# A change to a kernel

A Trainium2 kernel in raw Bass. Each change is traced through the code before it is run; then its result is given, and at the end why.

## The inputs

From the reference program:

~~~python
D_MODEL = 1024
BATCH = 1
SEQ = 256
DEPTH = 1
HEAD_DIM = 64
NSA_HEADS = 8
NSA_KV_GROUPS = 2
NSA_HPG = NSA_HEADS // NSA_KV_GROUPS
NSA_WIDTH = NSA_HEADS * HEAD_DIM
NSA_KV_COLS = NSA_KV_GROUPS * HEAD_DIM
FOX_HEADS = 8
FOX_WIDTH = FOX_HEADS * HEAD_DIM
CMP_BLOCK = 32
CMP_STRIDE = 16
CMP_HIDDEN = 256
SEL_BLOCK = 64
SEL_TOPN = 16
SEL_Q_BLOCK = 32
WINDOW = 512
Q_BLOCK = 128
N_EXPERTS = 32
TOP_K = 4
D_FF = D_MODEL
SWIGLU_LIMIT = 7.0
SWIGLU_ALPHA = 1.702
RMS_EPS = 1e-6
NEG_INF = -1e30
FORCED_SCORE = 1e9
S1 = NSA_WIDTH
S2 = S1 + 6 * NSA_KV_COLS
S3 = S2 + 3 * NSA_HEADS
S4 = S3 + 3 * FOX_WIDTH
S5 = S4 + FOX_HEADS
D_IN = S5 + 2 * D_MODEL
kernel_name = 'hybrid_nsa_fox_moe_block'
~~~

The reference program's inputs, by name, type and shape:

~~~text
x: float32 [1, 256, 1024]
g_attn: float32 [1, 1024]
w_in: float32 [1, 1024, 4896]
qn_nsa: float32 [1, 64]
kn_cmp: float32 [1, 64]
kn_sel: float32 [1, 64]
kn_win: float32 [1, 64]
pos_cmp_k: float32 [1, 32, 64]
w_ck1: float32 [1, 2048, 256]
b_ck1: float32 [1, 256]
w_ck2: float32 [1, 256, 64]
b_ck2: float32 [1, 64]
pos_cmp_v: float32 [1, 32, 64]
w_cv1: float32 [1, 2048, 256]
b_cv1: float32 [1, 256]
w_cv2: float32 [1, 256, 64]
b_cv2: float32 [1, 64]
b_nsa_gate: float32 [1, 24]
qn_fox: float32 [1, 64]
kn_fox: float32 [1, 64]
b_forget: float32 [1, 8]
w_up_nsa: float32 [1, 512, 1024]
w_up_fox: float32 [1, 512, 1024]
b_merge: float32 [1, 2048]
w_out: float32 [1, 1024, 1024]
g_mlp: float32 [1, 1024]
w_router: float32 [1, 1024, 32]
b_router: float32 [1, 32]
w_e_gate: float32 [1, 32, 1024, 1024]
b_e_gate: float32 [1, 32, 1024]
w_e_up: float32 [1, 32, 1024, 1024]
b_e_up: float32 [1, 32, 1024]
w_e_down: float32 [1, 32, 1024, 1024]
b_e_down: float32 [1, 32, 1024]
~~~

## The kernel

This version passes the check below. Parts that the changes do not touch are left out, as marked.

~~~python
import itertools
from contextlib import ExitStack
import concourse.bass as bass
from concourse import mybir
ALU = mybir.AluOpType
ACT = mybir.ActivationFunctionType
F32 = mybir.dt.float32
F32R = mybir.dt.float32r
I32 = mybir.dt.int32
AX = mybir.AxisListType
P = 128
T = 256
NT = T // P
# ... lines 14 to 16 left out
DE = DH + 1
# ... lines 18 to 20 left out
NC = 16
CMP_BLOCK, CMP_STRIDE = 32, 16
E = 32
C = 64
ROUNDS = T // C
# ... lines 26 to 32 left out
EX_SLOTS = 2 * len(PAIR_ORDER)
IN_HEADS = EX_SLOTS
STEPS = 4
BIASED = 16
SLOPES = [2.0 ** (-8.0 * (h + 1) / HN) for h in range(HN)]
# ... lines 38 to 46 left out
def build(nc, a, out):
    with ExitStack() as ctx:
        def sb(name, shape, dt=F32):
            return ctx.enter_context(nc.sbuf_tensor(name, shape, dt))
        def sem(name):
            return ctx.enter_context(nc.semaphore(name))
        banks = [ctx.enter_context(nc.psum_tensor(f"bank{i}", [P, 512], F32)) for i in range(4)]
        bank45 = ctx.enter_context(nc.psum_tensor("bank45", [P, 2, 512], F32))
        bank67 = ctx.enter_context(nc.psum_tensor("bank67", [P, 2, 512], F32))
        PJ = [banks[0], banks[1]]
# ... lines 57 to 65 stand in the diff
        LOGITS = [banks[0], banks[2]]
        LAST_TURN = [TB[0], banks[2]]
        with ExitStack() as parts:
            w_hi, w_lo = (parts.enter_context(nc.sbuf_tensor(n, [P, KD, 512], F32R)) for n in ("w_hi", "w_lo"))
            hT_hi, hT_lo = (parts.enter_context(nc.sbuf_tensor(n, [P, KD, T], F32R)) for n in ("hT_hi", "hT_lo"))
        ring = sb("ring", [P, EX_SLOTS, 4096])
        with ExitStack() as parts:
            xT_hi, xT_lo = (parts.enter_context(nc.sbuf_tensor(n, [P, KD, T], F32R)) for n in ("xT_hi", "xT_lo"))
        spare = sb("spare", [P, 2, 4096])
        x = sb("x", [P, NT, D])
        with ExitStack() as parts:
            oT_hi = parts.enter_context(nc.sbuf_tensor("oT_hi", [P, 4, 2, T], F32R))
        xn = sb("xn", [P, NT, D])
        rows = ring[:, 7, :]
        with ExitStack() as parts:
            oT_lo = parts.enter_context(nc.sbuf_tensor("oT_lo", [P, 4, 2, T], F32R))
        with ExitStack() as parts:
            parts.enter_context(nc.sbuf_tensor("expert_rows", [P, 1536], F32))
            bias_parts = parts.enter_context(nc.sbuf_tensor("bias_parts", [P, 2, 512], F32R))
            parts.enter_context(nc.sbuf_tensor("expert_values", [P, 2048], F32))
            y_hi = parts.enter_context(nc.sbuf_tensor("y_hi", [P, 512], F32R))
        OT_PLACE = (0, 3, 1, 2)
        heads = sb("heads", [P, 7200])
        hT = heads[:, 4096:6144].rearrange("p (k t) -> p k t", t=T)
        e_bias = heads[:, 2048:3072].rearrange("p (m n) -> p m n", m=2)
        late = ring[:, 6, :]
# ... lines 92 to 98 stand in the diff
        w_c2 = late[:, 1024:1280].rearrange("p (v c n) -> p v c n", v=2, c=2)
        w_r_wide = sb("w_r", [P, KD * E + P - E])
        w_r = w_r_wide[:, 0:KD * E].rearrange("p (k e) -> p k e", e=E)
        ident = sb("ident", [P, P])
        causal = sb("causal", [P, T])
        upto = sb("upto", [P, P])
        before = upto
# ... lines 106 to 109 left out
        slot_no = sb("slot_no", [P, C])
# ... lines 111 to 116 left out
        e_sel = sb("e_sel", [P, 2, 2 * C], F32R)
# ... lines 118 to 143 left out
        def hb(off, n=512):
            return heads[:, off:off + n]
# ... lines 146 to 148 left out
        e_g, e_sig, kept_0, e_h = (hb(2560 + 512 * i) for i in range(4))
# ... lines 150 to 160 left out
        def sm_(n, shape=None, **kw):
# ... lines 162 to 164 left out
            return v.rearrange(shape, **kw) if shape else v
# ... lines 166 to 181 left out
        slot_w = sm_(2)
# ... lines 183 to 193 left out
        cpT = work[:, 1280:1536].rearrange("p (t q) -> p t q", t=NT)
        tmp_up = work[:, 0:T]
        equal = work[:, 256:320].rearrange("p (t e) -> p t e", t=NT)
        count = work[:, 320:384].rearrange("p (t e) -> p t e", t=NT)
        chosen = work[:, 384:448].rearrange("p (t e) -> p t e", t=NT)
# ... lines 199 to 205 stand in the diff
        xT_in = [sem(f"xT_piece_in{i}") for i in range(len(X_PIECES))]
        vec_in, small_in, ebias_in, bdown_in, out_sent = map(sem, (
            "vec_in", "small_in", "ebias_in", "bdown_in", "out_sent"))
        w_c2_in, w_r_in = map(sem, ("w_c2_in", "w_r_in"))
        kv_in = [sem(f"kv_piece_in{i}" + ("_then_down_in_front" if i < 2 else "")) for i in range(4)]
        diag_made, r_spread, h_scaled, hn_hi_made, hn_lo_made = map(sem, (
            "diag_made", "r_spread", "h_scaled", "hn_hi_made", "hn_lo_made"))
        ring_in = [sem(f"ring_in{i}") for i in range(EX_SLOTS)] + [sem("in_heads")]
# ... lines 214 to 246 left out
        hotw_made, hotw_turned, hotT_made = sem("hotw_made"), sem("hotw_turned"), sem("hotT_made")
        half_done = {m: sem(f"expert_{m}_half_done") for m in ("gate", "up", "down")}
        mat_done = {m: sem(f"expert_{m}_done") for m in ("gate", "up", "down")}
        g_made, sig_made, up_read, eh_made, eh_turned, ehT_made = map(sem, (
            "g_made", "sig_made", "up_read", "eh_made", "eh_turned", "ehT_made"))
        y_kept, spread_done, added, rows_added = map(sem, (
            "y_kept", "spread_done", "added", "rows_added"))
# ... lines 254 to 262 stand in the diff
            + [([k[:, t] for t in range(NT)], kT, gain_of(row)) for k, kT, row in ((ks_tok, ksT, R_KS), (kw_tok, kwT, R_KW))]
        N_WIDE = len(WIDE)
        UNITS = [(fk_tok, fkT, 2 * i, gain_of(R_KF)) for i in range(4)] \
            + [(fq_tok, fqT, 2 * i, scaled[:, 20:21]) for i in range(4)]
# ... lines 267 to 273 left out
        block = ctx.enter_context(nc.Block())
# ... lines 275 to 278 left out
        slot_of = {name: RING[i % len(RING)] for i, name in enumerate(in_ring)}
        slot_of["cv1"] = IN_HEADS
        flat, view, arrives, n_in = {}, {}, {}, [0] * (EX_SLOTS + 1)
        for name, k, n in BLOCKS:
            s = slot_of[name]
            place = heads if s == IN_HEADS else ring[:, s, :]
# ... lines 285 to 324 left out
        def keep_low(eng, vec, j, made):
            eng.wait_ge(hi_made, j + 1)
            for w, (k, n) in split_piece(j)[0]:
                last = vec.tensor_tensor(w_lo[:, k, n], w, w_hi[:, k, n], ALU.subtract)
            last.then_inc(made, 1)
        def wait_block(eng, name):
            s, v = arrives[name]
            eng.wait_ge(ring_in[s], v)
        def place_of(m, u):
            return {"gate": 3 * u - 1, "up": 3 * u + 1, "down": 3 * u + 3}[m]
        FIRST_PLACE = {("gate", 0): 1, ("up", 0): 2, ("gate", 1): 3, ("down", 0): 4, ("up", 1): 5, ("gate", 2): 6,
                       ("down", 1): 7, ("up", 2): 8, ("down", 2): 9, ("up", 3): 10}
        IN_SPARE = ("gate", STEPS - 1)
        LAST_PLACE = {("up", STEPS - 1): 9, ("down", STEPS - 2): 10, ("down", STEPS - 1): 11}
# ... lines 339 to 342 left out
        def adds(n):
            if n == 0:
                return 0, 0
            if n == FIRST_PLACE["down", 0]:
                return 32, 32
            return 16, 16 if n < BY_HALVES or n % 3 == 0 else 0
        PER_GROUP = (48, 16)
        def count_at(n, h, base, in_last=False):
# ... lines 351 to 353 left out
            landed = n_in[slots_of(n)[h]] + sum(adds(i)[h] for i in range(n % 4, until + 1, 4)) - PER_GROUP[h]
            if in_last:
                landed += 16 * (n // 4 + 1 + (n % 4 == 3) - (h == 1 and n % 4 in (1, 3)))
            return landed + base * (PER_GROUP[h] // STEPS)
        FIRST_USED = [("gate", 0), ("up", 0), ("gate", 1)]
        INTO_USED = [("up", 0, 1), ("gate", 0, 2), ("up", 1, 1)]
# ... lines 360 to 374 stand in the diff
                sp.dma_start(x[:, t, :], a["x"][0, P * t:P * t + P, :]).then_inc(x_in[t], 16)
            def load_kv(i):
                k0, k1 = KV_PIECES[i]
                sp.dma_start(flat["kv"][:, 512 * k0:512 * k1],
                             a["w_kv"][P * 512 * k0:P * 512 * k1].rearrange("(p n) -> p n", p=P)).then_inc(
                                 (kv_in + [ring_in[slot_of["kv"]]])[i], 16)
# ... lines 381 to 384 left out
            def load(name):
                sp.dma_start(flat[name], a["w_" + name]).then_inc(ring_in[slot_of[name]], 16)
# ... lines 387 to 401 left out
            def source(m, h, e):
                src = a[ex_src[m]][bass.ds(e, 1)] if not isinstance(e, int) else a[ex_src[m]][e:e + 1]
                return src.rearrange("o p n -> p (o n)")[:, 4096 * h:4096 * h + 4096]
            def load_half(m, h, e, n):
                s = slots_of(n)[h]
                sp.dma_start(ring[:, s, :], source(m, h, e)).then_inc(ring_in[s], 16)
            def load_matrix(m, e, n):
# ... lines 409 to 411 left out
                sp.dma_start(ring[:, s:s + 2, :].rearrange("p s n -> p (s n)"), src).then_inc(ring_in[s], 16)
            def load_part(m, h, e, n, i):
                s = slots_of(n)[h]
                part = slice(2048 * i, 2048 * i + 2048)
# ... lines 416 to 424 stand in the diff
                    load_part("down", h, 0, FIRST_PLACE["down", 0], 0)
                for h in range(2):
                    sp.wait_ge(out_done, 2)
                    load_part("down", h, 0, FIRST_PLACE["down", 0], 1)
            def load_as_used(i):
# ... lines 430 to 435 left out
                sp.dma_start(ring[:, s, 2048:4096], source(m, h, e)[:, 2048:4096]).then_inc(second_in[i], 16)
# ... lines 437 to 439 left out
            def first_experts():
                def as_freed(m, e, of, done):
                    for h in range(2):
                        sp.wait_ge((half_done, mat_done)[h][of], done)
# ... lines 444 to 464 left out
                sp.wait_ge(mat_done["down"], 2)
# ... lines 466 to 469 left out
                sp.wait_ge(mat_done["down"], 3)
                load_matrix("up", STEPS, place_of("up", STEPS))
            def expert_body(base, u, last=False):
# ... lines 473 to 475 left out
                if last:
# ... lines 477 to 481 left out
                    if ends:
# ... lines 483 to 487 left out
                        sp.dma_start(ring[:, s, 0:1024 * 3], source("up", 1, E - 1)[:, 0:1024 * 3]).then_inc(ring_in[s], 16)
                        for h in range(2):
                            sp.wait_ge((half_done, mat_done)[h]["down"], prev)
                            s = slots_of(LAST_PLACE["down", u - 1])[h]
                            for i in range(2):
                                part = slice(2048 * i, 2048 * i + 2048)
                                sp.dma_start(ring[:, s, part], source("down", h, e_before)[:, part]).then_inc((ring_in[s], prev_in[h])[i], 16)
# ... lines 495 to 498 left out
                    for h in range(2):
                        sp.wait_ge((half_done, mat_done)[h]["down"], prev)
# ... lines 501 to 509 left out
                sp.wait_ge(mat_done["down"], now)
                load_matrix("up", e_next, place_of("up", u + 1))
            for name, _, _ in BLOCKS:
# ... lines 513 to 518 left out
                elif name == "out1":
                    sp.wait_ge(o_done, 2)
                    for half in range(2):
                        o = 1024 * 3 + 512 * half
                        sp.dma_start(kept_row[half], source("up", 1, E - 1)[:, o:o + 512]).then_inc(kept_in, 16)
# ... lines 524 to 537 left out
            total = sp.value_load(total_i[0:1, 0:1], min_val=E, max_val=ROUNDS * E)
            last_step = sp.value_load(total_i[0:1, 1:2], min_val=E - 1, max_val=ROUNDS * E - 1)
            more = sp.value_load(total_i[0:1, 2:3], min_val=0, max_val=ROUNDS * E - E)
            last_base = sp.snap(sp.to_reg(more + (E - STEPS)), min_val=E - STEPS, max_val=ROUNDS * E - STEPS)
            with sp.If(total > E):
                with sp.Fori(E - STEPS, last_base, STEPS) as base:
                    for u in range(STEPS):
                        expert_body(base, u)
            for u in range(1, STEPS):
                expert_body(last_base, u, True)
# ... lines 548 to 556 stand in the diff
            def step(ins):
                n[0] += 1
                ins.then_inc(pool_step, 1)
                pool.wait_ge(pool_step, n[0])
            step(nc.gpsimd.memset(minus_half, -0.5))
            step(nc.gpsimd.memset(ident[:, :], 0.0))
            nc.gpsimd.affine_select(out=ident[:, :], in_=ident[:, :], compare_op=ALU.not_equal, fill=1.0,
# ... lines 564 to 573 left out
            nc.gpsimd.iota(slot_no[:, :], pattern=[[1, C]], base=0, channel_multiplier=0,
                           allow_small_or_imprecise_dtypes=True)
            nc.gpsimd.iota(round_off[:, :], pattern=[[-C, ROUNDS]], base=-1, channel_multiplier=0,
# ... lines 577 to 588 left out
            def invert():
# ... lines 590 to 592 left out
                nc.gpsimd.tensor_tensor(r, r, minus_half[0:r.shape[0], 0:r.shape[1]], ALU.pow).then_inc(inv_made, 1)
# ... lines 594 to 606 left out
                nc.gpsimd.memset(slopes[:, h:h + 1], SLOPES[h])
            nc.gpsimd.memset(fq_tok[:, :, :, DH:DE], 1.0 / SCALE).then_inc(consts_made, 1)
            for _ in range(N_INV - NT):
                invert()
            for j in LOW_BY_GPSIMD:
# ... lines 612 to 622 stand in the diff
            def step(ins):
                n[0] += 1
                ins.then_inc(a_step, 1)
                act.wait_ge(a_step, n[0])
            def square_rows(t, squares):
# ... lines 628 to 630 left out
            def keep_high(j):
                parts, names = split_piece(j)
                for name in names:
                    wait_block(act, name)
                for w, (k, n) in parts:
                    last = nc.scalar.activation(w_hi[:, k, n], w, ACT.Copy)
                last.then_inc(hi_made, 1)
            def keep_high_x(k):
                act.wait_ge(xT_in[(0, 0, 1, 1, 2, 2, 2, 2)[k]], 16)
                nc.scalar.activation(xT_hi[:, k, :], hT[:, k, :], ACT.Copy, scale=gain_of(R_GA + k)).then_inc(hT_hi_made, 1)
            def keep_high_lead(k):
                act.wait_ge(kv_in[(0, 1, 2, 2, 3, 3)[k]], 16)
                nc.scalar.activation(w_hi[:, k, :], view["kv"][:, k, :], ACT.Copy).then_inc(hi_made, 1)
# ... lines 644 to 650 left out
            def keep_high_normed(i):
                act.wait_ge(h_scaled, i + 1)
                ks = slice(2 * i, 2 * i + 2)
                nc.scalar.activation(hT_hi[:, ks, :], hT[:, ks, :], ACT.Copy).then_inc(hn_hi_made, 1)
            def two(ap):
                return ap.unsqueeze(2).to_broadcast([P, G, 2, DH])
            def keep_unit_a(n):
                act.wait_ge(turned, n + 1)
                if n < N_WIDE:
                    _, dst, gain = WIDE[n]
                    ins = nc.scalar.activation(dst, TB[0][:, 0:T], ACT.Copy, scale=gain)
                else:
                    _, dst, h0, gain = UNITS[n - N_WIDE]
                    ins = nc.scalar.activation(dst[:, h0:h0 + 2, :], TB[0][0:DE, :].rearrange("p (h t) -> p h t", h=2), ACT.Copy,
                                               scale=gain[0:DE, :])
                ins.then_inc(kept_a, 1)
# ... lines 667 to 681 left out
            for i in range(12):
# ... lines 683 to 696 left out
                if b == 0:
# ... lines 698 to 701 left out
                    nc.scalar.activation(sq[i % 2][:, 0:P], ps[:, 256:384], ACT.Square, scale=r).then_inc(proj_read_a, 1)
                elif b == 1:
                    nc.scalar.activation(vw[:, t], ps[:, 128:256].rearrange("p (g d) -> p g d", g=G), ACT.Copy, scale=r)
                    nc.scalar.activation(sq[i % 2][:, 0:P], ps[:, 0:128], ACT.Square, scale=r).then_inc(proj_read_a, 1)
                    if t == 1:
                        act.wait_ge(gates_kept, 2)
                        nc.scalar.activation(gate[:, :, :], gates[:, :, 0:24], ACT.Tanh, scale=0.5).then_inc(gates_tanh, 1)
                        nc.scalar.activation(fa[:, :, :], gates[:, :, 24:32], ACT.Abs).then_inc(f_abs, 1)
                        act.wait_ge(f_abs, 1)
                        nc.scalar.activation(fb[:, :, :], fa[:, :, :], ACT.Exp, scale=-1.0).then_inc(f_exp, 1)
                        act.wait_ge(f_exp, 1)
                        nc.scalar.activation(fa[:, :, :], fb[:, :, :], ACT.Ln, bias=1.0).then_inc(f_ln, 1)
                elif b == 5:
                    nc.scalar.activation(fv[:, t], ps[:, :].rearrange("p (h d) -> p h d", h=HF), ACT.Copy, scale=r).then_inc(proj_read_a, 1)
                else:
                    nc.scalar.activation(sq[i % 2], ps[:, :], ACT.Square, scale=r).then_inc(proj_read_a, 1)
                if i == 7:
                    act.wait_ge(hid_in, 1)
                    nc.scalar.activation(hid_b, hid_b, ACT.Tanh, scale=0.7978845608028654).then_inc(hid_tanh, 1)
# ... lines 721 to 741 left out
            def keep_high_o(mix):
                act.wait_ge(o_done, mix + 1)
                for j in range(2):
                    nc.scalar.activation(oT_hi[:, OT_PLACE[2 * mix + j]], OB[j].rearrange("p (k t) -> p k t", k=2),
                                         ACT.Copy).then_inc(oT_hi_made, 1)
# ... lines 747 to 760 left out
            act.dma_start(b_down, a["b_e_down"][0]).then_inc(bdown_in, 16)
            for c in range(KD):
# ... lines 763 to 765 left out
                nc.scalar.activation(yT_hi[:, c, :], LIFT[c][:, 0:T], ACT.Copy).then_inc(yT_hi_made, 1)
            for kk in range(4, KD):
                act.wait_ge(out_used, kk - 3)
                keep_high(OUT + kk)
                if kk == 5:
                    act.wait_ge(ebias_in, 16)
                    nc.scalar.activation(bias_hi, e_bias[:, :, :], ACT.Copy).then_inc(bias_hi_made, 1)
            for t in range(NT):
# ... lines 774 to 777 left out
                nc.scalar.activation(xn[:, t, :].rearrange("q (h k p) -> q h p k", h=2, p=P),
                                            x[:, t, :].rearrange("q (h p k) -> q h p k", h=2, p=P),
                                            ACT.Copy, scale=rr[:, t:t + 1]).then_inc(xn_ready, 1)
            act.wait_ge(lg_moved, 1)
            nc.scalar.activation(lg[:, :, :], lg[:, :, :], ACT.Exp).then_inc(lg_exp, 1)
            def keep_y(done):
                act.wait_ge(slot_w_made, done)
                act.wait_ge(mat_done["down"], done)
                nc.scalar.activation(y_hi[:, :], banks[3][:, :], ACT.Copy, scale=slot_w[:, 0:1]).then_inc(y_kept, 1)
            def expert(it, first, ends=False):
                act.wait_ge(g_made, it + 1)
                nc.scalar.activation(e_sig, e_g, ACT.Sigmoid, scale=SWISH).then_inc(sig_made, 1)
# ... lines 790 to 793 left out
            total = act.value_load(total_i[0:1, 0:1], min_val=E, max_val=ROUNDS * E)
# ... lines 795 to 797 left out
            last_base = act.snap(act.to_reg(more + (E - STEPS)), min_val=E - STEPS, max_val=ROUNDS * E - STEPS)
            with act.Fori(STEPS, last_base, STEPS) as base:
                for u in range(STEPS):
                    expert(base + u, False)
# ... lines 802 to 816 stand in the diff
            def step(ins):
                n[0] += 1
                ins.then_inc(v_step, 1)
                dve.wait_ge(v_step, n[0])
# ... lines 821 to 830 left out
            def keep_low_x(k):
                dve.wait_ge(hT_hi_made, k + 1)
                nc.vector.scalar_tensor_tensor(out=xT_lo[:, k, :], in0=hT[:, k, :], scalar=gain_of(R_GA + k), in1=xT_hi[:, k, :],
                                               op0=ALU.mult, op1=ALU.subtract).then_inc(hT_lo_made, 1)
# ... lines 835 to 853 left out
            def keep_low_normed(i):
                dve.wait_ge(hn_hi_made, i + 1)
                ks = slice(2 * i, 2 * i + 2)
                nc.vector.tensor_tensor(hT_lo[:, ks, :], hT[:, ks, :], hT_hi[:, ks, :], ALU.subtract).then_inc(hn_lo_made, 1)
# ... lines 858 to 885 left out
            def make_blocks(v):
                dve.wait_ge(kv_turned, v + 1)
                tb = TB[v].rearrange("p (g t) -> p g t", g=G)
                for par in range(2):
                    lo = 64 * par
                    for half in range(2):
# ... lines 892 to 895 left out
                        dst = blk[v][lo:lo + 64, 8 * half:8 * half + 8, :, 0:NC - 1].rearrange("p m g i -> p g i m")
# ... lines 897 to 908 left out
            nc.vector.tensor_tensor(fb[:, :, :], fa[:, :, :], gates[:, :, 24:32], ALU.subtract).then_inc(f_neg, 1)
# ... lines 910 to 946 left out
            def keep_unit(n):
                dve.wait_ge(turned, n + 1)
                if n < N_WIDE:
                    _, dst, gain = WIDE[n]
                    ins = nc.vector.tensor_scalar(dst, TB[1][:, 0:T], gain, None, ALU.mult)
                else:
                    _, dst, h0, gain = UNITS[n - N_WIDE]
                    ins = nc.vector.tensor_scalar(dst[:, h0:h0 + 2, :], TB[1][0:DE, :].rearrange("p (h t) -> p h t", h=2),
                                                  gain[0:DE, :], None, ALU.mult)
                ins.then_inc(kept_v, 1)
# ... lines 957 to 963 left out
            nc.vector.tensor_tensor(before[:, :], upto[:, :], ident[:, :], ALU.subtract).then_inc(order_made, 1)
            nc.vector.tensor_copy(fk_tok[:, :, :, DH], OB[0][:, 0:16].rearrange("p (t h) -> p t h", t=NT)).then_inc(f_placed, 1)
# ... lines 966 to 1008 left out
            nc.vector.tensor_tensor(c3, c3, col(csum, NC), ALU.subtract).then_inc(cs_max, 1)
# ... lines 1010 to 1025 left out
            def row_max(i, u):
                m = 2 * i + u
                mask, scale = causal, (-SLOPES[(i % 4) + 4 * u] if i < 8 else -1.0)
# ... lines 1029 to 1035 left out
            def keep_pT(m):
                dve.wait_ge(p_turned, m + 1)
                nc.vector.tensor_copy(prT[m % 2], TB[m % 2][:, 0:384]).then_inc(pT_made, 1)
# ... lines 1039 to 1051 left out
            def keep_low_o(mix):
                for j in range(2):
                    dve.wait_ge(oT_hi_made, 2 * mix + j + 1)
                    i = OT_PLACE[2 * mix + j]
                    nc.vector.tensor_tensor(oT_lo[:, i], OB[j].rearrange("p (k t) -> p k t", k=2),
                                            oT_hi[:, i], ALU.subtract).then_inc(oT_lo_made, 1)
# ... lines 1058 to 1072 left out
            def keep_low_y(c):
                dve.wait_ge(yT_hi_made, c + 1)
                nc.vector.tensor_tensor(yT_lo[:, c, :], LIFT[c][:, 0:T], yT_hi[:, c, :], ALU.subtract).then_inc(yT_lo_made, 1)
# ... lines 1076 to 1125 left out
            def choose(t):
# ... lines 1127 to 1137 left out
                nc.vector.tensor_tensor(chosen[:, t, :], above[:, t, :], count[:, t, :], ALU.add).then_inc(sel_made, 1)
# ... lines 1139 to 1145 left out
            def keep_first(half):
                for i in range(2):
                    dve.wait_ge(first_gathered, 2 * half + i + 1)
                    c = 4 * half + 2 * i
                    nc.vector.tensor_tensor((ex_lead[0], ex_tail)[half][:, 2 * i:2 * i + 2, :],
                                            FIRST_BANKS[2 * half + i][:, 0:2 * P].rearrange("p (k s) -> p k s", k=2),
                                            col(gain_m[:, c:c + 2], 2 * C), ALU.mult).then_inc(first_rows, 1)
# ... lines 1153 to 1159 left out
            nc.vector.tensor_tensor(lg[:, :, :], logits, top8[:, :, 0:1].to_broadcast([P, NT, E]), ALU.subtract).then_inc(lg_moved, 1)
# ... lines 1161 to 1187 left out
            def expert(it, u, first, ends=False):
                k = [0]
                def chain(ins):
                    k[0] += 1
                    ins.then_inc(v_loop_step, 1)
# ... lines 1193 to 1217 left out
                nc.vector.tensor_scalar(e_g, banks[1][:, :], LIMIT, None, ALU.min).then_inc(g_made, 1)
# ... lines 1219 to 1233 left out
                nc.vector.tensor_scalar(banks[2][:, :], banks[2][:, :], LIMIT, -LIMIT, ALU.min, ALU.max).then_inc(up_read, 1)
# ... lines 1235 to 1237 left out
                chain(nc.vector.scalar_tensor_tensor(out=e_g, in0=banks[2][:, :], scalar=1.0, in1=e_g, op0=ALU.add, op1=ALU.mult))
                nc.vector.tensor_tensor(e_h.rearrange("q (k p) -> q p k", k=4), e_g.rearrange("q (p k) -> q p k", k=4),
                                        e_sig.rearrange("q (p k) -> q p k", k=4), ALU.mult).then_inc(eh_made, 1)
                assert k[0] == CHAIN
            def keep_hot(done, dst, i):
                dve.wait_ge(hotw_turned, done)
                nc.vector.tensor_reduce(slot_w[:, i:i + 1], bank45[:, 1, 0:T], AX.X, ALU.add).then_inc(slot_w_made, 1)
                nc.vector.tensor_scalar(dst[:, :, :], bank45[:, 1, 0:T].rearrange("p (t q) -> p t q", t=NT), 0.0, None,
                                        ALU.is_gt).then_inc(hotT_made, 1)
            def keep_y_low(done):
                dve.wait_ge(y_kept, done)
                nc.vector.scalar_tensor_tensor(out=y_lo[:, :], in0=banks[3][:, :], scalar=slot_w[:, 0:1], in1=y_hi[:, :],
                                               op0=ALU.mult, op1=ALU.subtract).then_inc(y_lo_made, 1)
            def keep_hT(done):
                dve.wait_ge(eh_turned, done)
                nc.vector.tensor_copy(e_hT, bank45[:, 0, :].rearrange("p (k h s) -> p k h s", h=2, s=C)).then_inc(ehT_made, 1)
            def next_sel(it, u):
# ... lines 1255 to 1257 left out
                nc.vector.tensor_copy(e_sel[:, (u + 1) % 2, :].rearrange("p (h s) -> p h s", h=2),
                                      sel.to_broadcast([P, 2, C])).then_inc(sel_ready, 1)
            def keep_x(i, u):
                if u % 2 == 0:
                    dst, c = ex_tail, 4
                else:
                    dst, c = ex_lead[((u + 1) // 2) % 2], 0
                dve.wait_ge(gathered, i)
                nc.vector.tensor_tensor(dst, banks[0][:, :].rearrange("p (k s) -> p k s", s=2 * C),
                                        col(gain_m[:, c:c + 4], 2 * C), ALU.mult).then_inc(ex_made, 1)
            def add_rows(i):
# ... lines 1269 to 1276 stand in the diff
            expert(0, 0, True)
            dve.wait_ge(route_made, 1)
            total = dve.value_load(total_i[0:1, 0:1], min_val=E, max_val=ROUNDS * E)
            for u in range(1, STEPS):
                expert(u, u, False)
            more = dve.value_load(total_i[0:1, 2:3], min_val=0, max_val=ROUNDS * E - E)
            last_base = dve.snap(dve.to_reg(more + (E - STEPS)), min_val=E - STEPS, max_val=ROUNDS * E - STEPS)
            with dve.Fori(STEPS, last_base, STEPS) as base:
                for u in range(STEPS):
                    expert(base + u, u, False)
            for u in range(STEPS):
                expert(last_base + u, u, False, u == STEPS - 1)
            keep_hot(total, last_hotT, 1)
            for i in range(2):
                dve.wait_ge(eh_turned, total + i)
# ... lines 1292 to 1313 stand in the diff
            pe.wait_ge(consts_made, 1)
            for _ in range(12):
                mm(OB[0][:, 0:P], ident[:, :], ident[:, :], start=True, stop=True)
            def project(i, name, n, between={}):
# ... lines 1318 to 1322 left out
                b, q = i // 2, slice(P * t, P * t + P)
# ... lines 1324 to 1341 left out
            def rows_of(u):
                return slice(DH * u, DH * u + DH)
            def turn_heads(n):
# ... lines 1345 to 1349 left out
                else:
                    src, dst, h0, gain = UNITS[n - N_WIDE]
# ... lines 1352 to 1394 left out
            mm(OB[1][:, 0:T], ones[:, :], diag_r.rearrange("p t q -> p (t q)"), start=True, stop=True).then_inc(r_spread, 1)
# ... lines 1396 to 1409 left out
            nc.tensor.transpose(S[0][:, P:2 * P], hid_a, ident[:, :]).then_inc(hid_turned, 1)
# ... lines 1411 to 1414 left out
            mm(OB[0][:, 8:16], upto[:, :], fb[:, 1, :], start=False, stop=True).then_inc(f_summed, 1)
# ... lines 1416 to 1632 left out
            mm(TB[0][:, 0:E], before[:, :], chosen[:, 0, :], start=True, stop=True).then_inc(pos_done, 1)
# ... lines 1634 to 1638 left out
            mm(TB[1][:, 0:E], before[:, :], chosen[:, 1, :], start=False, stop=True).then_inc(pos_done, 1)
# ... lines 1640 to 1659 left out
            def product(m, h, bank, lhs, it, base, u, first=False, in_last=False, between=None):
                in_first = isinstance(base, int)
                n = FIRST_PLACE.get((m, u)) if in_first else place_of(m, u)
                if in_last:
                    n = LAST_PLACE.get((m, u), n)
                if in_first and (m, u) == IN_SPARE:
                    pe.wait_ge(spare_in, 16)
                    w = spare[:, h, :].rearrange("p (k n) -> p k n", k=4)
                else:
                    s = slots_of(n)[h]
                    halves = in_first or m == "down" or (in_last and n not in (-1, 1))
                    by = h if halves else 0
                    pe.wait_ge(ring_in[slots_of(n)[by]], count_at(n, by, base, in_last))
                    w = ring[:, s, :].rearrange("p (k n) -> p k n", k=4)
                if h == 0 and m != "down" and not (first and m == "gate"):
                    pe.wait_ge(sel_ready, it + 1)
                    mm(bank[:, :], e_sel[:, u % 2, :], bias_parts[:, (m == "up") * 1, :], start=True, stop=False)
                for k in range(4):
                    kk = 4 * h + k
                    if between and k == 2:
                        between()
                    if not first and isinstance(base, int) and k == 2 and (m, h, u) in INTO_USED:
                        pe.wait_ge(second_in[INTO_USED.index((m, h, u))], 16)
                    if in_last and (m, u, k) == ("down", STEPS - 2, 2):
                        pe.wait_ge(prev_in[h], 32)
                    if first and m == "gate":
                        pe.wait_ge(first_rows, kk // 2 + 1)
                    kept = in_last and u == STEPS - 1 and (m, kk) == ("up", KD - 1)
                    if kept:
                        pe.wait_ge(kept_in, 32)
                    for half in range(2):
                        last = mm(bank[C * half:C * half + C, :], lhs(kk), kept_row[half] if kept else w[:, k, 512 * half:512 * half + 512],
                                  start=(kk == 0 and m == "down"), stop=(kk == KD - 1))
                    if first and k == 1 and (m, h) != ("up", 1):
                        last.then_inc(quarter_done, 1)
                last.then_inc((half_done, mat_done)[h][m], 1)
            def scatter(i, t, biased_half=None):
                if biased_half == 0 and t == 0:
                    pe.wait_ge(combT_made, 1)
                    pe.wait_ge(bdown_in, 16)
                if t == 0:
                    pe.wait_ge(y_lo_made, i + 1)
                    pe.wait_ge(hotT_made, i + 1)
                    if not (isinstance(i, int) and i == 0):
                        pe.wait_ge(rows_added, i * 2)
                for h in range(2):
                    if t == 1:
                        pe.wait_ge(added, i * 2 + h + 1)
                    if h == biased_half:
                        mm(bank67[:, h, :], combT[:, t, :], b_down[:, 512 * h:512 * h + 512], start=True, stop=False)
                for h in range(2):
                    mm(bank67[:, h, :], hotT[C * h:C * h + C, t, :], y_hi[C * h:C * h + C, :], start=h != biased_half, stop=False)
                for h in range(2):
                    mm(bank67[:, h, :], hotT[C * h:C * h + C, t, :], y_lo[C * h:C * h + C, :], start=False, stop=True).then_inc(spread_done, 1)
# ... lines 1714 to 1718 left out
            def turn_hot(done):
                pe.wait_ge(hotw_made, done)
# ... lines 1721 to 1723 left out
            def turn_h(done):
                pe.wait_ge(eh_made, done)
# ... lines 1726 to 1735 left out
            def expert(base, u, in_last=False, biased=False):
# ... lines 1737 to 1750 left out
                pe.wait_ge(ehT_made, it)
# ... lines 1752 to 1766 left out
            total = pe.value_load(total_i[0:1, 0:1], min_val=E, max_val=ROUNDS * E)
            last_step = pe.value_load(total_i[0:1, 1:2], min_val=E - 1, max_val=ROUNDS * E - 1)
# ... lines 1769 to 1771 left out
            last_base = pe.snap(pe.to_reg(more + (E - STEPS)), min_val=E - STEPS, max_val=ROUNDS * E - STEPS)
# ... lines 1773 to 1778 left out
            with pe.Fori(BIASED + STEPS, last_base, STEPS) as base:
                for u in range(STEPS):
                    expert(base, u)
            for u in range(STEPS - 1):
                expert(last_base, u, True)
            u = STEPS - 1
            it = last_base + u
            LAST_ORDER = [(m, h, back) for m, back in (("gate", 0), ("up", 0), ("down", 1)) for h in range(2)]
            def last_piece(i):
                m, h, back = LAST_ORDER[i]
                bank, rows = {"gate": (banks[1], x_of(u)), "up": (banks[2], x_of(u)), "down": (banks[3], h_of)}[m]
                product(m, h, bank, rows, it - back if back else it, last_base, u - back, False, True)
            pe.wait_ge(g_made, it)
            last_piece(0)
            turn_h(it)
            turn_hot(it)
            for i in range(1, 4):
                last_piece(i)
# ... lines 1797 to 1809 stand in the diff
                w_last.append((slots_of(n)[h], count_at(n, h, last_base, True)))
            def last_product(h, k, c):
                w = ring[:, w_last[h][0], :].rearrange("p (k n) -> p k n", k=4)
                for half in range(2):
                    o = 512 * half + 256 * c
                    last = mm(LAST_DOWN[c][C * half:C * half + C, 256 * c:256 * c + 256], last_hT[:, k, h, :], w[:, k, o:o + 256],
                              start=(h == 0 and k == 0), stop=(h == 1 and k == 3))
                return last
            for h in range(2):
                pe.wait_ge(ring_in[w_last[h][0]], w_last[h][1])
                if h == 0:
                    pe.wait_ge(ehT_made, total + 1)
                for c in range(2):
# ... lines 1823 to 1851 stand in the diff
    def pieces(w, k, cuts):
        w = w.reshape(k, P, -1)
        return np.concatenate([w[k0:k1].transpose(1, 0, 2).reshape(-1) for k0, k1 in cuts])
    v = {name: np.asarray(w)[0] for name, w in v.items()}
# ... lines 1856 to 1862 left out
    out["w_up_nsa"] = v["w_up_nsa"].reshape(G, 4, DH, D).transpose(0, 2, 1, 3).reshape(P, -1)
# ... lines 1864 to 1868 left out
    for r0, name in ((R_GA, "g_attn"), (R_GM, "g_mlp"), (R_PK, "pos_cmp_k"), (R_PV, "pos_cmp_v"), (R_BK1, "b_ck1"), (R_BV1, "b_cv1"),
                     (R_BM, "b_merge")):
        vec[r0:r0 + v[name].size // P] = v[name].reshape(-1, P)
# ... lines 1872 to 1874 left out
        vec[r, 0:DH] = v[name]
    across = np.concatenate([v["b_nsa_gate"], v["b_forget"], v["b_router"]])
    out["vectors"] = np.concatenate([vec.T, np.broadcast_to(across, (P, 64)),
                                     v["g_mlp"].reshape(2, P, 4).transpose(1, 0, 2).reshape(P, KD)], axis=1)
# ... lines 1879 to 1887 stand in the diff
    import concourse.bacc as _bacc
    from concourse import mybir as _mybir
    from concourse.bass_utils import run_bass_kernel_spmd as _run
    nc = _bacc.Bacc("TRN2", target_bir_lowering=False, num_devices=1, dynamic_dma_scratch_size=1024)
    arrays, args = {}, {}
    for name, v in lay_out(_np, inputs).items():
        arrays[f"in_{name}_dram"] = v
        args[name] = nc.dram_tensor(f"in_{name}_dram", v.shape, _mybir.dt.from_np(v.dtype), kind="ExternalInput").ap()
    out = nc.dram_tensor("out_0_dram", inputs["x"].shape, _mybir.dt.float32, kind="ExternalOutput").ap()
# ... lines 1897 to 1899 left out
~~~

## The check

Each version is built for the chip and then run in the instruction-level simulator with its race detector on. The run must end, and the outputs must be finite and agree with the reference within bounds. A version can fail by a data race, a semaphore race, a deadlock, NaN or inf, wrong values, a read of memory that it has not written, or a refusal by the build. The simulator fills memory that was never written with NaN and refuses most reads of bytes that still belong to an earlier tile.

## Change 1, to the kernel above

~~~diff
--- before.py
+++ after.py
@@ -57,9 +57,8 @@
         S = [banks[2], banks[3]]
         TB = [bank45[:, 0, :], bank45[:, 1, :]]
         OB = [bank67[:, 0, :], bank67[:, 1, :]]
-        LAST_BANKS = [[[banks[2], banks[3]], TB], [OB, [banks[0], banks[1]]]]
+        FINAL = [bank67, bank45]
         LAST_DOWN = [banks[1], banks[0]]
-        POOL_ADDS = [(0, 1, 1), (1, 0, 1)]
         PROJ = [bank67[:, 0, :], bank67[:, 1, :], banks[2], banks[3]] + [banks[0], banks[1]] * 4
         LIFT = [banks[0], banks[1], banks[2], banks[3], bank67[:, 0, :], bank67[:, 1, :], banks[0], banks[1]]
         FIRST_BANKS = [banks[2], banks[0], bank67[:, 0, :], bank45[:, 0, :]]
@@ -92,7 +91,8 @@
         with ExitStack() as parts:
             y_lo = parts.enter_context(nc.sbuf_tensor("y_lo", [P, 512], F32R))
             parts.enter_context(nc.sbuf_tensor("hot_rows", [P, 384], F32))
-            hotT, last_hotT = (parts.enter_context(nc.sbuf_tensor(n, [P, NT, P], F32R)) for n in ("hotT", "last_hotT"))
+            hotT = parts.enter_context(nc.sbuf_tensor("hotT", [P, NT, P], F32R))
+            last_hotT = parts.enter_context(nc.sbuf_tensor("last_hotT", [P, NT, P], F32))
         work = sb("work", [P, 2304])
         vcol = sb("vcol", [P, V_ALL])
         scaled = sb("scaled", [P, 21])
@@ -199,7 +199,7 @@
         comb = work[:, 448:512].rearrange("p (t e) -> p t e", t=NT)
         hot = work[:, 1536:1792].rearrange("p (t u s) -> p t u s", t=NT, u=2)
         hotw = work[:, 640:896].rearrange("p (t u s) -> p t u s", t=NT, u=2)
-        by_pool = [hb(2560 + 256 * i, 256) for i in range(2)]
+        y_last = e_g
         combT = work[0:E, 1152:1408].rearrange("p (t q) -> p t q", t=NT)
         logits = work[:, 1472:1536].rearrange("p (t e) -> p t e", t=NT)
         x_in = [sem(f"x_in{t}") for t in range(NT)]
@@ -254,9 +254,11 @@
         y_lo_made, slot_w_made = sem("y_lo_made"), sem("slot_weights_made")
         last_in = [sem(f"last_down_{h}_second_half_in") for h in range(2)]
         prev_in = kv_in[0:2]
-        last_down, last_spread, last_added = sem("last_down_half"), sem("last_spread"), sem("last_added")
+        last_piece_in = sem("last_down_piece_in")
+        last_down, last_spread = sem("last_down_half"), sem("last_spread")
         kept_in = sem("kept_row_in")
-        spread_copied, pool_added = sem("last_spread_copied"), sem("last_added_by_pool")
+        y_by_vector = sem("last_rows_kept_by_vector")
+        moved_a, moved_v = sem("last_columns_moved_by_scalar"), sem("last_columns_moved_by_vector")
         def gain_of(r):
             return vcol[:, r:r + 1]
         WIDE = [([q_tok[:, t, i] for t in range(NT)], qT[:, i, :], scaled[:, 16 + i:17 + i]) for i in range(4)] \
@@ -360,15 +362,12 @@
         ex_src = {"gate": "w_e_gate", "up": "w_e_up", "down": "w_e_down"}
         def col(ap, n):
             return ap.unsqueeze(2).to_broadcast([ap.shape[0], ap.shape[1], n])
-        xo = x[:, :, :].rearrange("p t (h c n) -> p t h c n", h=2, c=2)
+        def by_half(t):
+            return x[:, t, :].rearrange("p (c h n) -> p h c n", c=2, h=2)
         def send(eng, c, t):
-            done = [[(w in POOL_ADDS) for w in itertools.product(range(2), range(NT), range(2))
-                     if w <= (c, t, 1)].count(by) for by in (False, True)]
-            eng.wait_ge(last_added, done[0])
-            if done[1]:
-                eng.wait_ge(pool_added, done[1])
-            dst = out[0, P * t:P * t + P, :].rearrange("p (h c n) -> p h c n", h=2, c=2)
-            eng.dma_start(dst[:, :, c, :], xo[:, t, :, c, :]).then_inc(out_sent, 16)
+            eng.wait_ge(moved_a, c + 1)
+            eng.wait_ge(moved_v, c + 1)
+            eng.dma_start(out[0, P * t:P * t + P, 512 * c:512 * c + 512], x[:, t, 512 * c:512 * c + 512]).then_inc(out_sent, 16)
         @block.sync
         def _(sp):
             def load_x(t):
@@ -416,9 +415,10 @@
                 sp.dma_start(ring[:, s, part], source(m, h, e)[:, part]).then_inc(ring_in[s], 16)
             def load_quarters(h):
                 s = slots_of(LAST_PLACE["down", STEPS - 1])[h]
-                for i in range(2):
-                    part = slice(2048 * i, 2048 * i + 2048)
-                    sp.dma_start(ring[:, s, part], source("down", h, E - 1)[:, part]).then_inc((ring_in[s], last_in[h])[i], 16)
+                for o, n, landed in ((0, 2048, ring_in[s]),) + (((2048, 2048, last_in[0]),), ((2048, 1024, last_in[1]),
+                                                                                        (3072, 1024, last_piece_in)))[h]:
+                    part = slice(o, o + n)
+                    sp.dma_start(ring[:, s, part], source("down", h, E - 1)[:, part]).then_inc(landed, 16)
             def load_by_halves():
                 for h in range(2):
                     sp.wait_ge(last_half, 1)
@@ -548,9 +548,11 @@
             sp.wait_ge(mat_done["up"], last_step)
             for h in range(2):
                 load_quarters(h)
-            for c in range(2):
-                send(sp, c, 0)
-            sp.wait_ge(out_sent, 64)
+            sp.wait_ge(moved_a, 1)
+            sp.wait_ge(moved_v, 1)
+            sp.dma_start(out[0].rearrange("(t p) n -> p t n", p=P)[:, :, 0:512], x[:, :, 0:512]).then_inc(out_sent, 16)
+            send(sp, 1, 1)
+            sp.wait_ge(out_sent, 48)
         @block.gpsimd
         def _(pool):
             n = [0]
@@ -612,11 +614,6 @@
                 keep_low(pool, nc.gpsimd, j, lo_made)
             for t in range(NT):
                 invert()
-            pool.wait_ge(last_added, 1)
-            for i, (c, t, h) in enumerate(POOL_ADDS):
-                o = 512 * h + 256 * c
-                pool.wait_ge(spread_copied, i + 1)
-                nc.gpsimd.tensor_tensor(x[:, t, o:o + 256], x[:, t, o:o + 256], by_pool[i], ALU.add).then_inc(pool_added, 1)
         @block.scalar
         def _(act):
             n = [0]
@@ -802,15 +799,13 @@
             for u in range(STEPS):
                 expert(last_base + u, False, u == STEPS - 1)
             act.wait_ge(slot_w_made, total)
+            act.wait_ge(last_down, 1)
+            nc.scalar.activation(y_last[:, 0:256], LAST_DOWN[0][:, 0:256], ACT.Copy, scale=slot_w[:, 1:2]).then_inc(y_kept, 1)
             for c in range(2):
-                act.wait_ge(last_down, c + 1)
-                cols = slice(256 * c, 256 * c + 256)
-                nc.scalar.activation(y_hi[:, cols], LAST_DOWN[c][:, cols], ACT.Copy, scale=slot_w[:, 1:2]).then_inc(y_kept, 1)
-            for i, (c, t, h) in enumerate(POOL_ADDS):
-                act.wait_ge(last_spread, 2 * NT * c + 2 * t + h + 1)
-                nc.scalar.activation(by_pool[i], LAST_BANKS[c][t][h][:, 256 * c:256 * c + 256], ACT.Copy).then_inc(spread_copied, 1)
-            for c in range(2):
-                send(act, c, 1)
+                act.wait_ge(last_spread, c + 1)
+                nc.scalar.activation(x[:, :, 512 * c:512 * c + T], FINAL[c][:, 0, :].rearrange("p (t n) -> p t n", t=NT),
+                                     ACT.Copy).then_inc(moved_a, 1)
+            send(act, 1, 0)
         @block.vector
         def _(dve):
             n = [0]
@@ -1269,8 +1264,8 @@
                 for j in range(4):
                     t, h = j // 2, j % 2
                     dve.wait_ge(spread_done, i * 4 + j + 1)
-                    ins = nc.vector.tensor_tensor(x[:, t, 512 * h:512 * h + 512], x[:, t, 512 * h:512 * h + 512],
-                                                  bank67[:, j % 2, :], ALU.add)
+                    ins = nc.vector.tensor_tensor(by_half(t)[:, h], by_half(t)[:, h],
+                                                  bank67[:, h, :].rearrange("p (c n) -> p c n", c=2), ALU.add)
                     ins.then_inc(added if t == 0 else rows_added, 1)
             dve.wait_ge(comb_turned, 1)
             nc.vector.tensor_copy(combT, OB[1][0:E, 0:T].rearrange("p (t q) -> p t q", t=NT)).then_inc(combT_made, 1)
@@ -1292,22 +1287,12 @@
                 nc.vector.tensor_copy(last_hT[:, 2 * i:2 * i + 2], LAST_TURN[i][:, 256 * i:256 * i + 256].rearrange(
                     "p (k h s) -> p k h s", h=2, s=C)).then_inc(ehT_made, 1)
             keep_y_low(last_base + (STEPS - 1))
-            add_rows(last_base + (STEPS - 2))
+            dve.wait_ge(last_down, 2)
+            nc.vector.tensor_scalar(y_last[:, 256:512], LAST_DOWN[1][:, 256:512], slot_w[:, 1:2], None, ALU.mult).then_inc(y_by_vector, 1)
             for c in range(2):
-                dve.wait_ge(y_kept, total + c)
-                cols = slice(256 * c, 256 * c + 256)
-                nc.vector.scalar_tensor_tensor(out=y_lo[:, cols], in0=LAST_DOWN[c][:, cols], scalar=slot_w[:, 1:2], in1=y_hi[:, cols],
-                                               op0=ALU.mult, op1=ALU.subtract).then_inc(y_lo_made, 1)
-            dve.wait_ge(rows_added, (last_base + (STEPS - 1)) * 2)
-            for c in range(2):
-                for t in range(NT):
-                    for h in range(2):
-                        if (c, t, h) in POOL_ADDS:
-                            continue
-                        dve.wait_ge(last_spread, 2 * NT * c + 2 * t + h + 1)
-                        o = 512 * h + 256 * c
-                        nc.vector.tensor_tensor(x[:, t, o:o + 256], x[:, t, o:o + 256], LAST_BANKS[c][t][h][:, 256 * c:256 * c + 256],
-                                                ALU.add).then_inc(last_added, 1)
+                dve.wait_ge(last_spread, c + 1)
+                nc.vector.tensor_copy(x[:, :, 512 * c + T:512 * c + 2 * T],
+                                      FINAL[c][:, 1, :].rearrange("p (t n) -> p t n", t=NT)).then_inc(moved_v, 1)
         @block.tensor
         def _(pe):
             mm = nc.tensor.matmul
@@ -1797,13 +1782,31 @@
             pe.wait_ge(hotT_made, it)
             turn_hot(total)
             pe.wait_ge(ehT_made, it)
+            def add_x(c):
+                for h in range(2):
+                    for t in range(NT):
+                        mm(FINAL[c][:, h, T * t:T * t + T], ident[:, :], by_half(t)[:, h, c, :], start=t == 0, stop=False)
+            def spread_before(c):
+                if c == 0:
+                    pe.wait_ge(y_lo_made, it)
+                    pe.wait_ge(hotT_made, it)
+                for t in range(NT):
+                    for y in (y_hi, y_lo):
+                        for h in range(2):
+                            mm(FINAL[c][:, h, T * t:T * t + T], hotT[C * h:C * h + C, t, :], y[C * h:C * h + C, T * c:T * c + T],
+                               start=False, stop=False)
             last_piece(4)
+            pe.wait_ge(rows_added, (last_base + (STEPS - 2)) * 2)
+            add_x(0)
             for i in range(2):
                 pe.wait_ge(eh_made, total + i)
                 for k in range(2 * i, 2 * i + 2):
                     last = nc.tensor.transpose(LAST_TURN[i][:, P * k:P * k + P], e_h[:, P * k:P * k + P], ident[:, :])
                 last.then_inc(eh_turned, 1)
             last_piece(5)
+            pe.wait_ge(hotT_made, total)
+            pe.wait_ge(ehT_made, total)
+            add_x(1)
             w_last = []
             for h in range(2):
                 n = LAST_PLACE["down", STEPS - 1]
@@ -1823,29 +1826,27 @@
                     last_product(h, 0, c)
                     last_product(h, 1, c)
                 if h == 1:
-                    scatter(it - 1, 1)
+                    spread_before(1)
                 pe.wait_ge(last_in[h], 16)
                 for c in range(2):
                     last_product(h, 2, c)
-                    last = last_product(h, 3, c)
-                    if h == 1:
-                        last.then_inc(last_down, 1)
+                    if h == 0:
+                        last_product(h, 3, c)
                 if h == 0:
-                    scatter(it - 1, 0)
-            pe.wait_ge(hotT_made, total)
+                    spread_before(0)
+            pe.wait_ge(last_piece_in, 16)
             for c in range(2):
-                pe.wait_ge(y_kept, total + c)
-                if c == 1:
-                    pe.wait_ge(rows_added, last_step + last_step)
-                cols = slice(256 * c, 256 * c + 256)
+                last_product(1, 3, c).then_inc(last_down, 1)
+            for c in range(2):
+                if c == 0:
+                    pe.wait_ge(y_kept, total)
+                else:
+                    pe.wait_ge(y_by_vector, 1)
                 for t in range(NT):
                     for h in range(2):
-                        mm(LAST_BANKS[c][t][h][:, cols], last_hotT[C * h:C * h + C, t, :], y_hi[C * h:C * h + C, cols], start=True, stop=False)
-                    if t == 0:
-                        pe.wait_ge(y_lo_made, total + c)
-                    for h in range(2):
-                        mm(LAST_BANKS[c][t][h][:, cols], last_hotT[C * h:C * h + C, t, :], y_lo[C * h:C * h + C, cols],
-                           start=False, stop=True).then_inc(last_spread, 1)
+                        last = mm(FINAL[c][:, h, T * t:T * t + T], last_hotT[C * h:C * h + C, t, :], y_last[C * h:C * h + C, T * c:T * c + T],
+                                  start=False, stop=t == NT - 1)
+                last.then_inc(last_spread, 1)
 def lay_out(np, v):
     def rows(w, k):
         return w.reshape(k, P, -1).transpose(1, 0, 2).reshape(P, -1)
@@ -1879,9 +1880,11 @@
     out["bias_row"] = np.concatenate([v["b_ck2"], v["b_cv2"]])[None]
     out["expert_biases"] = np.concatenate([np.concatenate([v[b][:, 512 * (q // 2):512 * (q // 2) + 512] for q in range(4)], axis=0)
                                            for b in ("b_e_gate", "b_e_up")], axis=1)
+    across_columns = lambda w: w.reshape(w.shape[0], -1, 2, 2, 256).transpose(0, 1, 3, 2, 4).reshape(w.shape)
+    v["w_e_down"] = across_columns(v["w_e_down"])
     for name in ("w_e_gate", "w_e_up", "w_e_down"):
         out[name] = v[name].reshape(E, 2, P, 4 * D).transpose(0, 2, 1, 3).reshape(E, P, -1)
-    out["b_e_down"] = v["b_e_down"][None]
+    out["b_e_down"] = across_columns(v["b_e_down"])[None]
     return {name: np.ascontiguousarray(w) for name, w in out.items()}
 def kernel(**inputs):
     import numpy as _np
~~~

### Trace

1. The diff, hunk by hunk.
- Banks: `LAST_BANKS` and `POOL_ADDS` go; `FINAL = [bank67, bank45]` arrives.
- `last_hotT` becomes F32, allocated alone at the same size.
- `by_pool` goes; `y_last = e_g` (`heads[:, 2560:3072]`).
- Semaphores: `last_piece_in`, `y_by_vector`, `moved_a`, `moved_v` arrive; `last_added`, `spread_copied`, `pool_added` go.
- `by_half(t)` views x as (c h n); `send` waits on `moved_a`, `moved_v`.
- `load_quarters`: half 1 lands in pieces of 2048, 1024, 1024 columns.
- SP tail: one DMA of columns 0:512, `send(sp, 1, 1)`, `out_sent` 48.
- Pool tail removed.
- Act tail: writes `y_last[:, 0:256]`, copies `FINAL[c][:, 0]` into x, `send(act, 1, 0)`.
- `add_rows` adds through `by_half`.
- DVE tail: the last `add_rows` goes; writes `y_last[:, 256:512]`, copies `FINAL[c][:, 1]`.
- PE: `add_x`, `spread_before` replace the last two `scatter` calls; the final spread accumulates into `FINAL`.
- Layout: `across_columns` on `w_e_down` and `b_e_down`.

2. Numbers. With `more` = 0: total 32, last_base 28, `it` = 31 in the PE tail. Expert j raises its semaphores to j+1. `scatter(i)` waits `y_lo_made, i + 1` and `rows_added, i * 2`; `add_rows(i)` raises `rows_added` to 2i+2.

3. Do the column layouts agree? `across_columns` swaps the two middle axes of (2, 2, 256): new column 512h+256c+n holds old column 512c+256h+n. The down product puts new columns 512·half onto partitions `C * half`, so y[half h, 256c+n] is output column 512c+256h+n. `bank67[:, h]` split as (c n) is added to `by_half(t)[:, h]`, whose element (c, n) is x column 512c+256h+n. `b_down` takes the same swap and the same `512 * h` slice. At the end `FINAL[c][:, h, T*t+n]` goes to x[t, 512c+256h+n]: Act takes h = 0 (`512 * c:512 * c + T`), DVE h = 1. T = 256, so all views match.

4. Is x complete when `add_x(0)` reads it, and bank67 free? `pe.wait_ge(rows_added, (last_base + (STEPS - 2)) * 2)` is 60, reached by `add_rows(29)`. The removed `scatter(30, 0)` waited on the same 60. The t = 1 adds are DVE's last reads of bank67, and DVE's queue is strict FIFO, so the t = 0 adds precede them. Whether the detector derives their completion from that order the Trainium skill does not say. Earlier, `scatter(29, 1)` waited `added` to 60 on PE, which covers those adds explicitly; its call is in left-out lines.

5. Is bank45 free for `add_x(1)`? `bank45[:, 1]` is read by `keep_hot(total, last_hotT, 1)`, whose second instruction raises `hotT_made` to 32; PE waits `hotT_made, total`. `bank45[:, 0]` is `LAST_TURN[0]`; its copy raises `ehT_made` to 32, and PE waits `ehT_made, total`. `LAST_TURN[1]` is `banks[2]`, outside `FINAL`. The reduce in `keep_hot` raises `slot_w_made` only; the old code wrote TB[1] after the same `hotT_made, total` wait and after `y_kept`, which followed `slot_w_made`. Here its cover is the FIFO order ahead of the `hotT_made` instruction on the same engine.

6. Do the written-bits hold? In each bank `FINAL[c][:, h]`, only t = 0 has `start=True`. The Trainium skill, PSUM — Partial Sum Buffer, states that such a matmul clears the bits of the whole bank on the quadrants written, and that a later matmul without it overwrites where the bit is clear. So t = 1 (columns 256:512) overwrites stale data, and both column groups then accumulate. No other starting matmul touches bank67 or bank45 afterwards: transposes into `LAST_TURN[0]` precede `add_x(1)`, `last_piece` uses `banks[3]`, `last_product` uses `banks[1]`, `banks[0]`. `stop=t == NT - 1` sits on the last matmul in each bank.

7. Row tiles into one bank? The same page warns of writes from different row tiles into one bank. In `spread_before` and the final loop, h = 0 (rows 0:64) and h = 1 (rows 64:128) go to different banks. `add_x` uses all 128 rows, with other matmuls between it and the spreads, as the biased `scatter` mixes tile sizes within a group.

8. `spread_before` operands. `y_lo_made, 31` is raised by `keep_y_low(31)`, which waits `y_kept, 31`, so `y_hi` and `y_lo` hold expert 30. `hotT_made, 31` covers `hotT`; count 32 writes `last_hotT`. The tail no longer rewrites `y_hi`, so no overwrite follows. Deadlock? `keep_y_low(31)` needs the `eh_turned` transposes and `mat_done["down"]` 31, all issued by PE before `spread_before(0)`.

9. Who last touches `e_g` before `y_last` is written? DVE's `e_h` product reads it and raises `eh_made`; Act's sigmoid reads it earlier. PE waits `eh_made, total + i` before the transposes, then issues `last_product(1, 3, c)`, which raises `last_down`. Act waits `last_down, 1`, DVE `last_down, 2`: the chain orders both writes after the reads. Act reads `banks[1]` while PE writes `banks[0]`; DVE reads `banks[0]` after PE's last write. `slot_w[:, 1:2]`: Act waits `slot_w_made, total`. DVE has no own wait on it, but `last_down` 2 follows PE's `hotT_made` wait, and PE's path also passes copies issued later on DVE; several DVE instructions intervene.

10. Final spread. `y_kept, total` = 32 comes only from the new Act copy (the loop ends at 31); `y_by_vector, 1` has one increment. Both operands, `last_hotT` and `y_last`, are F32, as are `ident` and x in `add_x`. `last_spread` goes 1, 2 on the last matmul of each c; matmuls complete in order per the Trainium skill, TensorE: Matmul & The Clock Gate. Act reads bank h = 0 and DVE bank h = 1 of `FINAL[c]` while PE writes the other tensor. Their writes into x follow `add_x`'s reads through `last_spread`, and their columns are disjoint.

11. Piece loads. k = 0, 1 need columns 0:2048 (`ring_in`, still +16, so `count_at` holds). For h = 0, `last_in[0]` covers k = 2, 3. For h = 1, `last_in[1]` covers 2048:3072 (k = 2) and `last_piece_in` 3072:4096 (k = 3), waited before `last_product(1, 3, c)`, which carries `stop`. One DMA per semaphore.

12. Stores. SP's DMA covers both t, columns 0:512, after `moved_a` 1 and `moved_v` 1; the DRAM side carries the rearrange. `send(sp, 1, 1)` and `send(act, 1, 0)` wait for 2 on both. Three DMAs give 48. Each `moved` semaphore has a single incrementing engine. The removed pool block took waits only on removed semaphores, and the last `rows_added` wait of 62 left with its `add_rows`.

13. Weighing. No fault certain on every schedule was found. The riskiest new access is `add_x(1)` writing bank45 just after DVE's reads, closed by `pe.wait_ge(hotT_made, total)` and `pe.wait_ge(ehT_made, total)`; next is the shared-bank accumulation, closed by `start=t == 0`. Left-out lines around the last expert leave a small chance of a race or a refusal. The forecast is a pass.

Verdict before the run: it passes the check (chance of passing: 77 in 100).

### Result

The version passed the check. It also gave the right result on a Trainium2 chip.

## Why change 1 passed

A near version failed with a data race:

~~~text
PsumBankConflict: PSUM bank conflict (core 0): Activation READ(bank67) and the earlier DVE READ(bank67) both use PSUM bank 6, partitions 0-31, and nothing orders them: the earlier instruction is DVE instruction #1060 and engine Activation is only synchronized with DVE instructions through #1058.
Prior Instruction I-2708 : DVE TensorCopy wait:S[last_spread]>=1 out=[dt.float32@x_set+1024:[[2048, 128], [1, 512]]] in=[dt.float32@bank67_set+256:[[1024, 128], [512, 2], [1, 256]]]  update:S[second_tile_rows_moved]++1
[cut]
~~~

From that version to this one:

~~~diff
--- before.py
+++ after.py
@@ -259,5 +259,5 @@
         kept_in = sem("kept_row_in")
         y_by_vector = sem("last_rows_kept_by_vector")
-        out_rows = [sem("first_tile_rows_moved"), sem("second_tile_rows_moved")]
+        moved_a, moved_v = sem("last_columns_moved_by_scalar"), sem("last_columns_moved_by_vector")
         def gain_of(r):
             return vcol[:, r:r + 1]
@@ -366,5 +366,6 @@
             return x[:, t, :].rearrange("p (c h n) -> p h c n", c=2, h=2)
         def send(eng, c, t):
-            eng.wait_ge(out_rows[t], c + 1)
+            eng.wait_ge(moved_a, c + 1)
+            eng.wait_ge(moved_v, c + 1)
             eng.dma_start(out[0, P * t:P * t + P, 512 * c:512 * c + 512], x[:, t, 512 * c:512 * c + 512]).then_inc(out_sent, 16)
         @block.sync
@@ -548,6 +549,6 @@
             for h in range(2):
                 load_quarters(h)
-            for t in range(NT):
-                sp.wait_ge(out_rows[t], 1)
+            sp.wait_ge(moved_a, 1)
+            sp.wait_ge(moved_v, 1)
             sp.dma_start(out[0].rearrange("(t p) n -> p t n", p=P)[:, :, 0:512], x[:, :, 0:512]).then_inc(out_sent, 16)
             send(sp, 1, 1)
@@ -803,6 +804,6 @@
             for c in range(2):
                 act.wait_ge(last_spread, c + 1)
-                nc.scalar.activation(x[:, 0, 512 * c:512 * c + 512].rearrange("p (h n) -> p h n", h=2),
-                                     FINAL[c][:, :, 0:T], ACT.Copy).then_inc(out_rows[0], 1)
+                nc.scalar.activation(x[:, :, 512 * c:512 * c + T], FINAL[c][:, 0, :].rearrange("p (t n) -> p t n", t=NT),
+                                     ACT.Copy).then_inc(moved_a, 1)
             send(act, 1, 0)
         @block.vector
@@ -1291,6 +1292,6 @@
             for c in range(2):
                 dve.wait_ge(last_spread, c + 1)
-                nc.vector.tensor_copy(x[:, 1, 512 * c:512 * c + 512].rearrange("p (h n) -> p h n", h=2),
-                                      FINAL[c][:, :, T:2 * T]).then_inc(out_rows[1], 1)
+                nc.vector.tensor_copy(x[:, :, 512 * c + T:512 * c + 2 * T],
+                                      FINAL[c][:, 1, :].rearrange("p (t n) -> p t n", t=NT)).then_inc(moved_v, 1)
         @block.tensor
         def _(pe):
~~~

The closest point of failure is the final evacuation, where ScalarE and VectorE both wait only on `last_spread, c + 1` and so read `FINAL[c]` at the same time. The rule comes from the Trainium skill, PSUM — Partial Sum Buffer: two engines on one bank and quadrant collide, even when both read and their columns are disjoint, while different banks run clean.

This version splits the work by bank. ScalarE reads `FINAL[c][:, 0, :]` and VectorE reads `FINAL[c][:, 1, :]`; index h picks one 512-column fp32 bank. For c = 0 TensorE meanwhile writes `bank45`, the other tensor.

The near version split by token tile: `FINAL[c][:, :, 0:T]` and `FINAL[c][:, :, T:2 * T]`, each spanning both banks. Its message names the VectorE side: a TensorCopy waiting `last_spread>=1`, reading `bank67_set+256` with pattern `[512, 2], [1, 256]`, that is columns 256:512 of both banks, in bank 6 against an unordered Activation read. That Activation read is likely the `FINAL[c][:, :, 0:T]` copy at c = 0. Message and skill page agree, and the page reports status 1004 and wrong data for such a pair; no chip run of the near version is shown.

With the split by bank, each engine writes 256 of every 512 output columns for both tiles, so `send` waits on both `moved_a` and `moved_v`.

The trace in hindsight. Step 10 decided it: ScalarE on bank h = 0 and VectorE on bank h = 1 of `FINAL[c]`, though in one sentence and unranked in step 13. Step 10's "while PE writes the other tensor" holds for c = 0 only; at c = 1 TensorE has finished. Step 9's "Act reads `banks[1]` while PE writes `banks[0]`" and the counts 60, 62, 48 recount correctly. Steps 4, 8 and 9 rested on left-out lines: the `scatter(29, 1)` call, ScalarE's call of `keep_y(31)` behind `y_kept` 31, the last expert's `eh_made` counts. The pass settles, for the detector, the doubts on queue order in steps 4, 5 and 9, and the F32 operands' build.

To carry over. When a PSUM evacuation is split between ScalarE and VectorE behind one shared wait, work out which banks each access pattern touches: a split by columns inside a bank collides even for two reads, a split by bank does not. Then check that each store waits on every engine that wrote its columns.
